# Gate-matrix to experts hand-over: early load of `xs`, last grid store left in flight, SBUF sides and store semaphores rearranged

A Trainium2 kernel in raw Bass, reviewed for correctness before it was run.

## The reference

~~~python
import jax
import jax.numpy as jnp
from jax import lax
import numpy as np
D_MODEL = 2048
BATCH = 1
SEQ = 512
DEPTH = 1
SB_HEADS = 16
SB_HEAD_DIM = 64
SB_WIDTH = SB_HEADS * SB_HEAD_DIM
SB_BLOCK = 128
RWKV_HEADS = 16
RWKV_HEAD_DIM = 64
RWKV_WIDTH = RWKV_HEADS * RWKV_HEAD_DIM
DECAY_LORA = 64
ICLR_LORA = 64
GATE_LORA = 160
N_SHIFT_MIX = 6
GN_EPS = 64e-5
IN_COLS = 3 * SB_WIDTH + 4 * RWKV_WIDTH + 2 * D_MODEL
IN_SPLITS = (SB_WIDTH, 2 * SB_WIDTH, 3 * SB_WIDTH,
             3 * SB_WIDTH + RWKV_WIDTH, 3 * SB_WIDTH + 2 * RWKV_WIDTH,
             3 * SB_WIDTH + 3 * RWKV_WIDTH, 3 * SB_WIDTH + 4 * RWKV_WIDTH,
             3 * SB_WIDTH + 4 * RWKV_WIDTH + D_MODEL)
PEER_HEADS = 8
PEER_TOPK = 16
N_KEYS = 128
N_EXPERTS = N_KEYS * N_KEYS
PEER_KEY_DIM = 256
PEER_CHUNK = 128
PLE_DIM = 256
LN_EPS = 1e-5
DEEPNORM_ALPHA = (2 * DEPTH) ** 0.25
DEEPNORM_BETA = (8 * DEPTH) ** -0.25
kernel_name = 'hybrid_stickbreak_rwkv7_peer_block'
def _layer_norm(x, g, b):
    xf = x.astype(jnp.float32)
    mu = jnp.mean(xf, axis=-1, keepdims=True)
    var = jnp.mean(jnp.square(xf - mu), axis=-1, keepdims=True)
    return ((xf - mu) * lax.rsqrt(var + LN_EPS) * g + b).astype(x.dtype)
def _shift_lerp(z, mu):
    prev = jnp.pad(z, ((0, 0), (1, 0), (0, 0)))[:, :-1]
    return z + (prev - z) * mu
def _stick_breaking_attention(q, k, v):
    b, t, h, dh = q.shape
    n_blocks = t // SB_BLOCK
    scale = dh ** -0.5
    q_blocks = q.reshape(b, n_blocks, SB_BLOCK, h, dh).transpose(1, 0, 3, 2, 4)
    k_t = k.transpose(0, 2, 1, 3)
    v_t = v.transpose(0, 2, 1, 3)
    key_pos = jnp.arange(t)
    starts = jnp.arange(n_blocks) * SB_BLOCK
    def block(args):
        q_blk, start = args
        z = jnp.einsum('bhqd,bhkd->bhqk', q_blk, k_t).astype(jnp.float32) * scale
        q_pos = start + jnp.arange(SB_BLOCK)
        causal = key_pos[None, :] < q_pos[:, None]
        log_keep = jnp.where(causal, jax.nn.log_sigmoid(-z), 0.0)
        log_later = lax.cumsum(log_keep, axis=3, reverse=True) - log_keep
        w = jnp.where(causal, jnp.exp(jax.nn.log_sigmoid(z) + log_later), 0.0)
        return jnp.einsum('bhqk,bhkd->bhqd', w.astype(v_t.dtype), v_t)
    out = lax.map(block, (q_blocks, starts))
    return out.transpose(1, 0, 3, 2, 4).reshape(b, t, h * dh)
def _rwkv7_scan(r, log_w, k, v, a_vec, b_vec):
    bsz, _, h, n = r.shape
    def step(state, inp):
        r_t, lw_t, k_t, v_t, a_t, b_t = inp
        sa = jnp.einsum('bhvk,bhk->bhv', state, a_t)
        state = (state * jnp.exp(lw_t)[:, :, None, :]
                 + sa[..., None] * b_t[:, :, None, :]
                 + v_t[..., None] * k_t[:, :, None, :])
        return state, jnp.einsum('bhvk,bhk->bhv', state, r_t)
    xs = tuple(z.astype(jnp.float32).transpose(1, 0, 2, 3) for z in (r, log_w, k, v, a_vec, b_vec))
    _, y = lax.scan(step, jnp.zeros((bsz, h, n, n), jnp.float32), xs)
    return y.transpose(1, 0, 2, 3)
def _rwkv7_time_mix(r_in, k_in, v_in, c_in, mu, w0, w_lora1, w_lora2, a0, a_lora1, a_lora2,
                    g_lora1, g_lora2, k_k, k_a, r_k, lnx_w, lnx_b):
    bsz, t, _ = r_in.shape
    def heads(z):
        return z.reshape(bsz, t, RWKV_HEADS, RWKV_HEAD_DIM)
    r = _shift_lerp(r_in, mu[0])
    k = _shift_lerp(k_in, mu[1])
    v = _shift_lerp(v_in, mu[2])
    xw = _shift_lerp(c_in, mu[3])
    xa = _shift_lerp(c_in, mu[4])
    xg = _shift_lerp(c_in, mu[5])
    w = -jax.nn.softplus(-(w0 + jnp.tanh(xw @ w_lora1) @ w_lora2)) - 0.5
    log_decay = -jnp.exp(w.astype(jnp.float32))
    a = jax.nn.sigmoid(a0 + (xa @ a_lora1) @ a_lora2)
    g = jax.nn.sigmoid(xg @ g_lora1) @ g_lora2
    kk = heads(k * k_k).astype(jnp.float32)
    kk = kk / jnp.maximum(jnp.sqrt(jnp.sum(kk * kk, axis=-1, keepdims=True)), 1e-12)
    k = k * (1.0 + (a - 1.0) * k_a)
    rh, kh, vh, ah = heads(r), heads(k), heads(v), heads(a)
    y = _rwkv7_scan(rh, heads(log_decay), kh, vh, -kk, kk * ah)
    mean = jnp.mean(y, axis=-1, keepdims=True)
    var = jnp.mean(jnp.square(y - mean), axis=-1, keepdims=True)
    y = ((y - mean) * lax.rsqrt(var + GN_EPS)).reshape(bsz, t, RWKV_WIDTH) * lnx_w + lnx_b
    bonus = jnp.sum(rh * kh * r_k, axis=-1, keepdims=True) * vh
    y = y.astype(r_in.dtype) + bonus.reshape(bsz, t, RWKV_WIDTH)
    return y * g
def _peer_ffn(x, w_q, sub_keys, expert_u, expert_v):
    bsz, t, d = x.shape
    q = (x @ w_q).reshape(bsz, t, PEER_HEADS, 2, PEER_KEY_DIM // 2)
    s = jnp.einsum('bthcd,cnd->bthcn', q, sub_keys).astype(jnp.float32)
    top_s, top_i = lax.top_k(s, PEER_TOPK)
    cand_s = top_s[..., 0, :, None] + top_s[..., 1, None, :]
    cand_i = top_i[..., 0, :, None] * N_KEYS + top_i[..., 1, None, :]
    cand_s = cand_s.reshape(bsz, t, PEER_HEADS, PEER_TOPK * PEER_TOPK)
    cand_i = cand_i.reshape(bsz, t, PEER_HEADS, PEER_TOPK * PEER_TOPK)
    best_s, best_pos = lax.top_k(cand_s, PEER_TOPK)
    expert_idx = jnp.take_along_axis(cand_i, best_pos, axis=-1)
    gate = jax.nn.softmax(best_s, axis=-1)
    n_chunks = (bsz * t) // PEER_CHUNK
    n_sel = PEER_HEADS * PEER_TOPK
    xs = x.reshape(n_chunks, PEER_CHUNK, d)
    idx = expert_idx.reshape(n_chunks, PEER_CHUNK, n_sel)
    gs = gate.reshape(n_chunks, PEER_CHUNK, n_sel).astype(x.dtype)
    def chunk(args):
        xc, ic, gc = args
        u = jnp.take(expert_u, ic, axis=0)
        act = jax.nn.gelu(jnp.einsum('cd,cjd->cj', xc, u), approximate=False) * gc
        return jnp.einsum('cj,cjd->cd', act, jnp.take(expert_v, ic, axis=0))
    return lax.map(chunk, (xs, idx, gs)).reshape(bsz, t, d)
def setup_inputs(seed: int = 0) -> dict:
    key = jax.random.key(seed)
    ks = jax.random.split(key, 32)
    f32 = jnp.float32
    L = DEPTH
    def nrm(k, shape, scale):
        return jax.random.normal(k, shape, f32) * scale
    return {
        'x': nrm(ks[0], (BATCH, SEQ, D_MODEL), 1.0),
        'p': nrm(ks[1], (DEPTH, BATCH, SEQ, PLE_DIM), 1.0),
        'w_in': nrm(ks[2], (L, D_MODEL, IN_COLS), D_MODEL ** -0.5),
        'rwkv_mu': jax.random.uniform(ks[3], (L, N_SHIFT_MIX, RWKV_WIDTH), f32),
        'rwkv_w0': jax.random.uniform(ks[4], (L, RWKV_WIDTH), f32, -2.0, 1.0),
        'rwkv_w_lora1': nrm(ks[5], (L, RWKV_WIDTH, DECAY_LORA), RWKV_WIDTH ** -0.5),
        'rwkv_w_lora2': nrm(ks[6], (L, DECAY_LORA, RWKV_WIDTH), 0.1 * DECAY_LORA ** -0.5),
        'rwkv_a0': nrm(ks[7], (L, RWKV_WIDTH), 0.1),
        'rwkv_a_lora1': nrm(ks[8], (L, RWKV_WIDTH, ICLR_LORA), RWKV_WIDTH ** -0.5),
        'rwkv_a_lora2': nrm(ks[9], (L, ICLR_LORA, RWKV_WIDTH), 0.5 * ICLR_LORA ** -0.5),
        'rwkv_g_lora1': nrm(ks[10], (L, RWKV_WIDTH, GATE_LORA), RWKV_WIDTH ** -0.5),
        'rwkv_g_lora2': nrm(ks[11], (L, GATE_LORA, RWKV_WIDTH), GATE_LORA ** -0.5),
        'rwkv_k_k': 0.85 + nrm(ks[12], (L, RWKV_WIDTH), 0.05),
        'rwkv_k_a': 1.0 + nrm(ks[13], (L, RWKV_WIDTH), 0.05),
        'rwkv_r_k': nrm(ks[14], (L, RWKV_HEADS, RWKV_HEAD_DIM), 0.1),
        'rwkv_lnx_w': 1.0 + nrm(ks[15], (L, RWKV_WIDTH), 0.02),
        'rwkv_lnx_b': nrm(ks[16], (L, RWKV_WIDTH), 0.02),
        'w_up_a': nrm(ks[17], (L, SB_WIDTH, D_MODEL), SB_WIDTH ** -0.5),
        'w_up_b': nrm(ks[18], (L, RWKV_WIDTH, D_MODEL), RWKV_WIDTH ** -0.5),
        'w_o': nrm(ks[19], (L, D_MODEL, D_MODEL), DEEPNORM_BETA * D_MODEL ** -0.5),
        'ln1_w': 1.0 + nrm(ks[20], (L, D_MODEL), 0.02),
        'ln1_b': nrm(ks[21], (L, D_MODEL), 0.02),
        'peer_w_q': nrm(ks[22], (L, D_MODEL, PEER_HEADS * PEER_KEY_DIM), D_MODEL ** -0.5),
        'peer_sub_keys': nrm(ks[23], (L, 2, N_KEYS, PEER_KEY_DIM // 2), (PEER_KEY_DIM // 2) ** -0.5),
        'peer_u': nrm(ks[24], (L, N_EXPERTS, D_MODEL), D_MODEL ** -0.5),
        'peer_v': nrm(ks[25], (L, N_EXPERTS, D_MODEL), DEEPNORM_BETA),
        'ple_w_gate': nrm(ks[26], (L, D_MODEL, D_MODEL), D_MODEL ** -0.5),
        'ple_w_proj': nrm(ks[27], (L, PLE_DIM, D_MODEL), DEEPNORM_BETA * PLE_DIM ** -0.5),
        'ln2_w': 1.0 + nrm(ks[28], (L, D_MODEL), 0.02),
        'ln2_b': nrm(ks[29], (L, D_MODEL), 0.02),
    }
def reference(x, p, w_in, rwkv_mu, rwkv_w0, rwkv_w_lora1, rwkv_w_lora2, rwkv_a0, rwkv_a_lora1,
              rwkv_a_lora2, rwkv_g_lora1, rwkv_g_lora2, rwkv_k_k, rwkv_k_a, rwkv_r_k, rwkv_lnx_w,
              rwkv_lnx_b, w_up_a, w_up_b, w_o, ln1_w, ln1_b, peer_w_q, peer_sub_keys, peer_u, peer_v,
              ple_w_gate, ple_w_proj, ln2_w, ln2_b):
    bsz, t, _ = x.shape
    for i in range(DEPTH):
        proj = x @ w_in[i]
        sb_q, sb_k, sb_v, rw_r, rw_k, rw_v, rw_c, gate_a, gate_b = jnp.split(proj, IN_SPLITS, axis=-1)
        y_a = _stick_breaking_attention(
            sb_q.reshape(bsz, t, SB_HEADS, SB_HEAD_DIM),
            sb_k.reshape(bsz, t, SB_HEADS, SB_HEAD_DIM),
            sb_v.reshape(bsz, t, SB_HEADS, SB_HEAD_DIM)) @ w_up_a[i]
        y_b = _rwkv7_time_mix(
            rw_r, rw_k, rw_v, rw_c, rwkv_mu[i], rwkv_w0[i], rwkv_w_lora1[i], rwkv_w_lora2[i],
            rwkv_a0[i], rwkv_a_lora1[i], rwkv_a_lora2[i], rwkv_g_lora1[i], rwkv_g_lora2[i],
            rwkv_k_k[i], rwkv_k_a[i], rwkv_r_k[i], rwkv_lnx_w[i], rwkv_lnx_b[i]) @ w_up_b[i]
        mixed = (jax.nn.sigmoid(gate_a) * y_a + jax.nn.sigmoid(gate_b) * y_b) @ w_o[i]
        x = _layer_norm(DEEPNORM_ALPHA * x + mixed, ln1_w[i], ln1_b[i])
        ffn = _peer_ffn(x, peer_w_q[i], peer_sub_keys[i], peer_u[i], peer_v[i])
        ple = jax.nn.sigmoid(x @ ple_w_gate[i]) * (p[i] @ ple_w_proj[i])
        x = _layer_norm(DEEPNORM_ALPHA * x + ffn + ple, ln2_w[i], ln2_b[i])
    return x
_drawn_inputs = setup_inputs
def setup_inputs(seed=0):
    import zlib
    import numpy as np
    out = dict(_drawn_inputs(seed))
    spreads = {}
    factors = {'rwkv_w_lora1': 4.77,
     'rwkv_w_lora2': 4.732,
     'rwkv_k_k': 4.881,
     'rwkv_lnx_w': 3.706,
     'rwkv_lnx_b': 4.149,
     'ln2_w': 2.735,
     'ln2_b': 2.851}
    for name, (base, spread) in spreads.items():
        noise = np.random.default_rng([zlib.crc32(name.encode()), seed]).standard_normal(out[name].shape)
        drawn = base * np.exp(spread * noise) if base else spread * noise
        out[name] = jnp.asarray(drawn.astype(out[name].dtype))
    for name, factor in factors.items():
        out[name] = (out[name] * factor).astype(out[name].dtype)
    return out
~~~

## The kernel before

This version passed the check below.

Parts that the change does not touch are left out, as marked.

~~~python
import itertools
import math
from contextlib import ExitStack
import concourse.bass as bass
from concourse import mybir
P = 128
T = 512
D = 2048
KT = D // P
NB = T // P
IN_COLS = 11264
F32 = mybir.dt.float32
F32R = mybir.dt.float32r
U32 = mybir.dt.uint32
ALU = mybir.AluOpType
ACT = mybir.ActivationFunctionType
AX = mybir.AxisListType.X
def semaphores(nc, ctx, prefix):
    made = []
    def sem(name):
        made.append(nc.alloc_semaphore(prefix + name))
        return made[-1]
# ... lines 23 to 27 left out
class Steps:
    def __init__(self, eng_sem, first, names):
        self.sem, self.first, self.names = eng_sem, first, names.split()
    def at(self, turn, name):
# ... lines 32 to 59 left out
def split(act, dve, part, whole, hi, lo, done):
    if part == "hi":
        return act.activation(hi, whole, ACT.Copy).then_inc(done, 1)
    return dve.tensor_tensor(lo, whole, hi.bitcast(F32), ALU.subtract).then_inc(done, 1)
def product(pe, out, lhs, rhs, first, last):
    for n, (a, b) in enumerate(((0, 0), (0, 1), (1, 0))):
        mm = pe.matmul(out, lhs[a], rhs[b], start=(first and n == 0), stop=(last and n == 2))
    return mm
TURNED = IN_COLS // P
def turn_view(expert_u):
    return expert_u.rearrange("o (b g i) (a j) -> (o b) a i g j", g=4, i=32, a=4)
def turn(dve, out, raw, q):
    return dve.transpose(out.rearrange("p c (g i) -> p g c i", i=32),
                         raw[:, :, q * P:(q + 1) * P].rearrange("p g (c i) -> p g c i", i=32))
def project_in(nc, x, w_in, proj_t, expert_u, turned_d):
    GW = 256
    NQ = IN_COLS // P
    Q = 4
# ... lines 78 to 80 left out
    with ExitStack() as ctx:
        sem = semaphores(nc, ctx, "a_")
        def sb(name, shape, dt=F32):
            return ctx.enter_context(nc.sbuf_tensor("a_" + name, shape, dt))
# ... lines 85 to 92 left out
        ps = ctx.enter_context(nc.psum_tensor("a_ps", [P, 8, T], F32))
# ... lines 94 to 115 left out
        def _(sp):
# ... lines 117 to 121 left out
            def store(g, u, dst):
                for o in out_done:
                    sp.wait_ge(o, g + 3)
                sp.dma_start(dst, ob[u][:, :, :]).then_inc(stored[u], 16)
            def load_u(q, r):
                for z in range(4):
                    src = uv[q, z] if isinstance(q, int) else uv[bass.ds(q, 1), z].rearrange("b i g j -> (b i) g j")
# ... lines 129 to 217 left out
L = 64
NC = T // L
HD = 64
W = 1024
MB = W // P
H = W // HD
OFF_R = 3 * W
PARAMS = ["rwkv_w0", "rwkv_a0", "rwkv_k_k", "rwkv_k_a", "rwkv_r_k", "rwkv_lnx_w", "rwkv_lnx_b"]
DECAY = -math.exp(-0.5)
def rwkv_prepare(nc, proj_t, rwkv_mu, vecs, w_lora1, w_lora2, a_lora1, a_lora2, g_lora1, g_lora2,
# ... lines 228 to 230 left out
    with ExitStack() as ctx:
        def sb(name, shape, dt=F32):
            return ctx.enter_context(nc.sbuf_tensor("b_" + name, shape, dt))
        sem = semaphores(nc, ctx, "b_")
        ident = sb("ident", [P, P])
        ones = sb("ones", [P, P])
# ... lines 237 to 266 left out
        ps = ctx.enter_context(nc.psum_tensor("b_ps", [P, 8, T], F32))
# ... lines 268 to 272 left out
        NV = 6 + len(PARAMS)
# ... lines 274 to 298 left out
        def stores(sp, m):
            sp.wait_ge(s["act"], ac_.at(m, "gate"))
            sp.dma_start(gate_d[m], gs[:, :]).then_inc(s["st_g"], 16)
            sp.wait_ge(s["dve"], dv_.at(m, "bonus"))
            sp.dma_start(ar_d[:, :, m].rearrange("c p j -> p c j"), ar[:, :, :, :].rearrange("p c a l -> p c (a l)"))\
# ... lines 304 to 312 left out
        def _(sp):
            sp.dma_start(rows[0:6 * MB, :], rwkv_mu.rearrange("o i (m p) -> (o i m) p", p=P)).then_inc(s["rows_in"], 16)
            for n, vec in enumerate(vecs):
                sp.dma_start(rows[(6 + n) * MB:(7 + n) * MB, :], vec).then_inc(s["rows_in"], 16)
            for t, d in ((w1, w_lora1), (a1, a_lora1), (g1, g_lora1)):
                sp.dma_start(t[:, :, :], d.rearrange("o (m p) c -> p (o m) c", p=P)).then_inc(s["wl_in"], 16)
# ... lines 319 to 343 left out
        def _(pe):
            pe.wait_ge(s["const"], 13)
            pe.wait_ge(s["rows_in"], 16 * (1 + len(PARAMS)))
            pe.transpose(ps[:, 7, 0:NV * MB], rows[:, :], ident[0:NV * MB, 0:NV * MB]).then_inc(s["pe"], 1)
            pe.wait_ge(s["wl_in"], 16 * 7)
            for m in range(MB):
# ... lines 350 to 531 left out
def rwkv_scan(nc, ar_d, bk_t_d, g_d, v_d, decay_d, wt_d, y_d):
    with ExitStack() as ctx:
        def sb(name, shape, dt=F32):
            return ctx.enter_context(nc.sbuf_tensor("s_" + name, shape, dt))
        sem = semaphores(nc, ctx, "s_")
        ar = [sb(f"ar{u}", [P, MB, 2 * L]) for u in range(2)]
        bkt = [sb(f"bkt{u}", [P, MB, P]) for u in range(2)]
# ... lines 539 to 546 left out
        ps = ctx.enter_context(nc.psum_tensor("s_ps", [P, 8, T], F32))
# ... lines 548 to 557 left out
        X, U, Y, S = (bank_pair(n) for n in range(4))
# ... lines 559 to 586 left out
        def _(pe):
            with pe.Fori(0, NC // 2) as i:
                for u in range(2):
# ... lines 590 to 602 left out
                    for half in range(2):
                        if half == 0:
                            pe.wait_ge(dv_.sem, dv_.at(n, "x0"))
                        else:
                            pe.wait_ge(ac_.sem, ac_.at(n, "x1"))
                        pe.sem_inc(seq, 1)
                        for h in range(8 * half, 8 * half + 8):
# ... lines 610 to 633 left out
        def _(act):
# ... lines 635 to 638 left out
            with act.Fori(0, NC // 2) as i:
                for u in range(2):
                    c = Turn(act, ac_, i * 2 + u)
                    act.wait_ge(pe_.sem, pe_.at(c.turn, "x1"))
                    c.mark("x1", act.copy(xs[:, 8:16, :].rearrange("p h j -> p (h j)"), X[0:L, hw:2 * hw]))
                    act.wait_ge(pe_.sem, pe_.at(c.turn, "u1"))
# ... lines 645 to 680 left out
NPAIR = MB
EXP_LN_SET = 6
def attention_and_inverse(nc, proj_t, at_d, g_d, wt_d):
# ... lines 684 to 686 left out
    TOTAL = sum(width)
    with ExitStack() as ctx:
        def sb(name, shape, dt=F32):
            return ctx.enter_context(nc.sbuf_tensor("d_" + name, shape, dt))
        sem = semaphores(nc, ctx, "d_")
        ident = sb("ident", [P, P])
        tri = sb("tri", [P, P])
# ... lines 694 to 701 left out
        ps = ctx.enter_context(nc.psum_tensor("d_ps", [P, 8, T], F32))
# ... lines 703 to 712 left out
        block = ctx.enter_context(nc.Block())
        def dram(p, first):
            if isinstance(p, int):
                return pv[first + p]
# ... lines 717 to 751 left out
        def _(pool):
# ... lines 753 to 758 left out
            def causal(tile, done):
                pool.affine_select(out=tile[:, :, 0:P], in_=tile[:, :, 0:P], compare_op=ALU.is_gt, fill=0.0,
                                   base=0, pattern=[[0, NB], [1, P]], channel_multiplier=-1).then_inc(done, 1)
            def first(p, e):
                pool.wait_ge(sum_done[e], p + 1)
                pool.wait_ge(ln_done[e], p + 1)
# ... lines 765 to 837 left out
        def _(act):
            def scale(p, b):
                act.wait_ge(qkv_in[b], (p - b) * 24 + 48)
                act.activation(qs[b][:, :], qkv[b][:, 0, :], ACT.Copy, scale=HD ** -0.5).then_inc(scaled, 1)
            def first(p, e, b):
                if e == 0:
                    act.wait_ge(v_turned, p + 1)
# ... lines 845 to 889 left out
GN_EPS = 64e-5
LN_EPS = 1e-5
ALPHA = 2 ** 0.25
GATE_A, GATE_B = 7 * MB, 7 * MB + KT
def rwkv_finish(nc, y_d, cols_d, bonus_d, gate_d, yb2):
    with ExitStack() as ctx:
        def sb(name, shape, dt=F32):
            return ctx.enter_context(nc.sbuf_tensor("e_" + name, shape, dt))
        sem = semaphores(nc, ctx, "e_")
        ident = sb("ident", [P, P])
        y = sb("y", [P, NB, W])
# ... lines 901 to 906 left out
        ps = ctx.enter_context(nc.psum_tensor("e_ps", [P, 8, T], F32))
# ... lines 908 to 916 left out
        def _(sp):
# ... lines 918 to 921 left out
            sp.dma_start(bonus[:, :, :], bonus_d.rearrange("m p t -> p m t")).then_inc(rest_in, 16)
            sp.dma_start(gate[:, :, :], gate_d.rearrange("m p t -> p m t")).then_inc(rest_in, 16)
        @block.vector
        def _(dve):
# ... lines 926 to 976 left out
def mix(nc, proj_t, at_d, yb2, w_up_a, w_up_b, mixed):
    GB, GW, G = 2, 256, D // 256
    UNITS = 2 * KT
    with ExitStack() as ctx:
        def sb(name, shape, dt=F32):
            return ctx.enter_context(nc.sbuf_tensor("m_" + name, shape, dt))
        sem = semaphores(nc, ctx, "m_")
        at2 = [sb(f"at{p}", [P, MB, T], F32R) for p in range(2)]
        raw = [sb(f"raw{q}", [P, MB, GW]) for q in range(4)]
# ... lines 986 to 988 left out
        ps = ctx.enter_context(nc.psum_tensor("m_ps", [P, 8, T], F32))
# ... lines 990 to 999 left out
        def _(sp):
# ... lines 1001 to 1008 left out
            for g in range(G):
# ... lines 1010 to 1018 left out
                for s in range(2):
                    sp.dma_start(gt[g % 2][:, s, :, :], gv[s][g]).then_inc(gt_in[g % 2], 16)
        @block.tensor
        def _(pe):
# ... lines 1023 to 1091 left out
class Norm:
    def __init__(self, nc, ctx, prefix, sem, early=False):
        self.rings = NB if early else 2
        self.early = early
        self.stats = [ctx.enter_context(nc.sbuf_tensor(f"{prefix}_stats{u}", [P, 4, 6], F32)) for u in range(self.rings)]
        self.mv = [ctx.enter_context(nc.sbuf_tensor(f"{prefix}_mv{u}", [P, 3], F32)) for u in range(self.rings)]
# ... lines 1098 to 1137 left out
def out_project(nc, mixed, w_o, x, ln_w, ln_b, x1_d):
    GW, G = 512, D // 512
    KQ = 4
    PIECES = G * (KT // KQ)
    with ExitStack() as ctx:
        def sb(name, shape, dt=F32):
            return ctx.enter_context(nc.sbuf_tensor("o_" + name, shape, dt))
        sem = semaphores(nc, ctx, "o_")
        ident = sb("ident", [P, P])
        raw = [sb(f"raw{u}", [P, KQ, GW]) for u in range(3)]
# ... lines 1148 to 1151 left out
        ps = ctx.enter_context(nc.psum_tensor("o_ps", [P, 8, T], F32))
# ... lines 1153 to 1162 left out
        def _(sp):
# ... lines 1164 to 1172 left out
            for n in range(NB):
                sp.wait_ge(norm.steps.sem, norm.steps.at(n, "shift"))
                sp.dma_start(x1_d[n * P:(n + 1) * P, :], res[:, n, :]).then_inc(stored, 16)
            sp.wait_ge(stored, 16 * NB)
        @block.tensor
# ... lines 1178 to 1264 left out
PH = 8
TOPK = 16
NKEY = 128
LEAST = -3.0e38
SEL = PH * TOPK
PD = 256
FOLD = 4
FEW = P // FOLD
FETCH = P + FEW
DENSE = T - FETCH
JOBS = SEL + SEL // FOLD
KEPT = 3
def route(nc, x2, w_q, sub_keys, p_in, w_gate, w_proj, x1_d, found, gates, fetch_idx, fetch_gates, base_d, xs_d):
    GW = 256
    NJ = 2 * PH
    CW, CG, KQ, KP = 512, D // 512, 4, PD // P
    PIECE = KT // KQ + 1
    NR = CG * PIECE
    with ExitStack() as ctx:
        def sb(name, shape, dt=F32):
            return ctx.enter_context(nc.sbuf_tensor("f_" + name, shape, dt))
        sem = semaphores(nc, ctx, "f_")
        ident = sb("ident", [P, P])
        keys = sb("keys", [P, 2, P])
# ... lines 1289 to 1309 left out
        ps = ctx.enter_context(nc.psum_tensor("f_ps", [P, 8, T], F32))
# ... lines 1311 to 1386 left out
        def _(sp):
# ... lines 1388 to 1398 left out
            def load_x1(g):
                for n in range(NB):
                    if g >= 1:
                        sp.wait_ge(based, (g - 1) * NB + n + 1)
                    sp.dma_start(x1c[n][:, :], x1_d[n * P:(n + 1) * P, g * CW:(g + 1) * CW]).then_inc(x1c_in[n], 16)
            def store_base(g):
                for n in range(NB):
# ... lines 1406 to 1408 left out
            for r in range(NR):
# ... lines 1410 to 1413 left out
                g, kq = divmod(r, PIECE)
                sp.dma_start(raw_piece(r), pjv[g] if kq == PIECE - 1 else gv[g, kq]).then_inc(piece_in[r % 4], 16)
                if kq == PIECE - 1 and g >= 1:
                    store_base(g - 1)
# ... lines 1418 to 1420 left out
            for f in range(FOLD):
                rows, cols = slice(f * FEW, (f + 1) * FEW), slice(f * SEL // FOLD, (f + 1) * SEL // FOLD)
                sp.dma_start(fetch_idx[1][rows, :], few_idx[:, cols]).then_inc(few_moved, 16)
                sp.dma_start(fetch_gates[1][rows, :], few_gates[:, cols]).then_inc(few_moved, 16)
            sp.wait_ge(few_moved, 32 * FOLD)
            sp.wait_ge(xs_stored, 16 * 32)
# ... lines 1427 to 1544 left out
        def _(dve):
# ... lines 1546 to 1561 left out
            for h in range(PH):
# ... lines 1563 to 1591 left out
                for i in range(2):
                    c.mark(f"sum{i}", dve.tensor_reduce(found[i][:, :, h * TOPK:(h + 1) * TOPK],
                                                        match[i][:, :, :].rearrange("p (n k) a -> p n k a", k=TOPK),
                                                        AX, ALU.add))
                dve.wait_ge(hd.sem, hd.at(h, "sum1"))
                here = slice(h * TOPK, (h + 1) * TOPK)
                c.mark("index", dve.scalar_tensor_tensor(fetch_idx[0][:, here], found[0][:, 0, here], float(NKEY),
                                                         found[1][:, 0, here], ALU.mult, ALU.add))
                c.mark("index_few", dve.scalar_tensor_tensor(few_idx[:, here], found[0][0:FEW, 1, here], float(NKEY),
                                                             found[1][0:FEW, 1, here], ALU.mult, ALU.add))
            c = Turn(dve, sm, 0)
            b3 = best[:, :, :, :].rearrange("p n h k -> p (n h) k")
            sums = total[:, :, :].rearrange("p n h -> p (n h)")
            over = [P, NB * PH, TOPK]
            c.then("first", dve.tensor_copy(sums, b3[:, :, 0]))
            c.mark("less", dve.tensor_tensor(b3, b3, sums.unsqueeze(2).broadcast_to(over), ALU.subtract))
            dve.wait_ge(exped, 1)
            c.then("sum", dve.tensor_reduce(sums, b3, AX, ALU.add))
            c.then("inverse", dve.reciprocal(sums, sums))
            c.mark("gate", dve.tensor_tensor(gates[:, :, :].rearrange("p n (h k) -> p (n h) k", k=TOPK), b3,
                                             sums.unsqueeze(2).broadcast_to(over), ALU.mult))
            c.mark("gate_first", dve.tensor_tensor(fetch_gates[0][:, :].rearrange("p (h k) -> p h k", k=TOPK),
                                                   best[:, 0, :, :], total[:, 0, :].unsqueeze(2)
                                                   .broadcast_to([P, PH, TOPK]), ALU.mult))
            c.mark("gate_few", dve.tensor_tensor(
                few_gates[:, :].rearrange("p (h k) -> p h k", k=TOPK), best[0:FEW, 1, :, :],
                total[0:FEW, 1, :].unsqueeze(2).broadcast_to([FEW, PH, TOPK]), ALU.mult))
def gate_matrix(nc, found, gates, gate_d):
    QUAD = 4
    NQ = P // QUAD
    SKIP = (FETCH - P) // QUAD
    UNITS = DENSE // QUAD
    RING = 4
    with ExitStack() as ctx:
        def sb(name, shape, dt=F32):
            return ctx.enter_context(nc.sbuf_tensor("g_" + name, shape, dt))
        sem = semaphores(nc, ctx, "g_")
        ident = sb("ident", [P, P])
        iota = sb("iota", [P, NKEY], mybir.dt.int32)
        iota_f = sb("iota_f", [P, NKEY])
        by_choice = [sb(f"by_choice{n}", [P, 3, P]) for n in range(NB - 1)]
        left = [sb(f"left{r}", [P, QUAD, NKEY]) for r in range(RING)]
        right = [sb(f"right{r}", [P, QUAD, NKEY]) for r in range(RING)]
        grid = [sb(f"grid{u}", [P, NKEY, P]) for u in range(2)]
        ps = ctx.enter_context(nc.psum_tensor("g_ps", [P, 8, T], F32))
        const, named, turned, kept = sem("const"), sem("named"), sem("turned"), sem("kept")
        ones_made, made, grid_kept = sem("ones_made"), sem("made"), sem("grid_kept")
        grid_stored = [sem(f"grid_stored{u}") for u in range(2)]
        block = ctx.enter_context(nc.Block())
        @block.gpsimd
        def _(pool):
            c = Setup(pool, const)
            c.identity(ident)
            c.step(pool.iota(iota[:, :], pattern=[[1, NKEY]], base=0, channel_multiplier=0))
            assert c.n == 3
        @block.sync
        def _(sp):
            gv = gate_d.rearrange("b n t -> n b t")
            for n in range(NB - 1):
                sp.wait_ge(grid_kept, NQ * (n + 1) - SKIP)
                first = FETCH - P if n == 0 else 0
                t = P * (n + 1) - FETCH
                sp.dma_start(gv[:, :, t + first:t + P], grid[n % 2][:, :, first:P]).then_inc(grid_stored[n % 2], 16)
            for u in range(2):
                sp.wait_ge(grid_stored[u], 16 * ((NB - u) // 2))
        @block.tensor
        def _(pe):
            pe.wait_ge(const, 2)
            for n in range(NB - 1):
                for i, z in enumerate((found[0], found[1], gates)):
                    t = pe.transpose(ps[:, n, i * P:(i + 1) * P], z[:, n + 1, :], ident[:, :])
                t.then_inc(turned, 1)
            for u in range(UNITS):
                pe.wait_ge(ones_made, u + 1)
                if u >= RING:
                    pe.wait_ge(grid_kept, u - RING + 1)
                for i in range(QUAD):
                    mm = pe.matmul(ps[:, 4 + u % RING, i * P:(i + 1) * P], left[u % RING][:, i, :],
                                   right[u % RING][:, i, :], start=True, stop=True)
                mm.then_inc(made, 1)
        @block.scalar
        def _(act):
            for n in range(NB - 1):
                act.wait_ge(turned, n + 1)
                act.copy(by_choice[n][:, :, :].rearrange("p c t -> p (c t)"), ps[:, n, 0:3 * P]).then_inc(kept, 1)
            for u in range(UNITS):
                n, v = divmod(u + SKIP, NQ)
                act.wait_ge(made, u + 1)
                if n >= 2 and v == 0:
                    act.wait_ge(grid_stored[n % 2], 16 * (n // 2))
                act.copy(grid[n % 2][:, :, v * QUAD:(v + 1) * QUAD],
                         ps[:, 4 + u % RING, :].rearrange("p (i b) -> p b i", b=NKEY)).then_inc(grid_kept, 1)
        @block.vector
        def _(dve):
            dve.wait_ge(const, 3)
            dve.tensor_copy(iota_f[:, :], iota[:, :]).then_inc(named, 1)
            dve.wait_ge(named, 1)
            for u in range(UNITS):
                n, v = divmod(u + SKIP, NQ)
                dve.wait_ge(kept, n + 1)
                if u >= RING:
                    dve.wait_ge(made, u - RING + 1)
                for i in range(QUAD):
                    t = v * QUAD + i
                    first, second, gate = (by_choice[n][:, c, t:t + 1] for c in range(3))
                    dve.tensor_scalar(left[u % RING][:, i, :], iota_f[:, :], second, gate, ALU.is_equal, ALU.mult)
                    ins = dve.tensor_scalar(right[u % RING][:, i, :], iota_f[:, :], first, None, ALU.is_equal)
                ins.then_inc(ones_made, 1)
def experts(nc, x1_d, xs_d, gate_d, fetch_idx, fetch_gates, expert_u, turned_d, expert_v, yt, yt_last, y_fetch):
    STEPS = NKEY
    GRP, Q = 4, 4
    GROUPS = STEPS // GRP
    CH, ADDED = KT, KT - KEPT
    HB = 2
    YB = 8 - HB - KEPT
    AR, RR, UR, VR, WR = 7, 4, 3, 2, 3
    SLOTS = (1, 2, 3, 5, 6, 7, 9, 10, 11, 13)
    with ExitStack() as ctx:
        def sb(name, shape, dt=F32):
            return ctx.enter_context(nc.sbuf_tensor("h_" + name, shape, dt))
        sem = semaphores(nc, ctx, "h_")
        xs = [sb(f"xs{p}", [P, KT, DENSE], F32R) for p in range(2)]
        u_raw = [sb(f"u_raw{r}", [P, D // 2]) for r in range(UR)]
        u_turn = [sb(f"u_turn{r}", [P, Q, P]) for r in range(2)]
        ut = [[sb(f"ut{p}{r}", [P, Q, P], F32R) for r in range(WR)] for p in range(2)]
        v_raw = [sb(f"v_raw{r}", [P, GRP, Q * P]) for r in range(VR)]
        v = [[sb(f"v{p}{r}", [P, GRP, P], F32R) for r in range(WR)] for p in range(2)]
        a = [[sb(f"a{p}{r}", [P, DENSE], F32R) for r in range(AR)] for p in range(2)]
        hid, gt = yt_last[0], yt_last[1:]
        rows = [sb(f"rows{r}", [P, D]) for r in range(RR)]
        x1 = [sb(f"x1_{n}", [P, D]) for n in ("first", "few")]
        acts = sb("acts", [P, JOBS])
        ps = ctx.enter_context(nc.psum_tensor("h_ps", [P, 8, T], F32))
        xs_in, x1_in = sem("xs_in"), sem("x1_in")
        u_in = [sem(f"u_in{r}") for r in range(UR)]
        v_in = [sem(f"v_in{r}") for r in range(VR)]
        gt_in = [sem(f"gt_in{r}") for r in range(2)]
        row_in = [sem(f"row_in{r}") for r in range(RR)]
        u_turned, u_hi, u_lo, h_used = sem("u_turned"), sem("u_hi"), sem("u_lo"), sem("h_used")
        gelu_done, a_gated, a_hi, a_lo = sem("gelu_done"), sem("a_gated"), sem("a_hi"), sem("a_lo")
        v_hi, v_lo, y_made, y_added, y_kept = sem("v_hi"), sem("v_lo"), sem("y_made"), sem("y_added"), sem("y_kept")
        cleared, row_used, dot_gelu, dot_act = sem("cleared"), sem("row_used"), sem("dot_gelu"), sem("dot_act")
        block = ctx.enter_context(nc.Block())
        uv = turn_view(expert_u)
        u_rows, v_rows = (z.rearrange("o e d -> (o e) d") for z in (expert_u, expert_v))
        vv = expert_v.rearrange("o (b g n) (c d) -> (o g) c n b d", b=GRP, n=P, c=Q)
        last = STEPS + GRP
        def block_of(s):
            return s % GRP * GROUPS + s // GRP
        def is_raw(s):
            return block_of(s) >= TURNED
        raw_before = [sum(is_raw(z) for z in range(s)) for s in range(STEPS + 1)]
        in_before = [sum(64 if is_raw(z // 2) else 16 for z in range(h % UR, h + 1, UR)) for h in range(2 * STEPS)]
        def job(j):
            few = j % 5 == 4
            return int(few), j // 5 if few else j // 5 * 4 + j % 5
        def use(r):
            if r == 0 or r == 2 * JOBS - 1:
# ... lines 1750 to 1757 left out
        def u_quarter(s, q):
            if is_raw(s):
                return u_turn[q % 2][:, :, :]
            h = 2 * s + q // 2
            return u_raw[h % UR][:, q % 2 * Q * P:(q % 2 + 1) * Q * P].rearrange("p (c e) -> p c e", e=P)
        @block.sync
        def _(sp):
            def load_u(h):
                s = h // 2
                if h >= UR:
                    sp.wait_ge(u_lo, 2 * (h - UR) + 2)
                b = block_of(s)
                half = slice(h % 2 * (Q * P // 2), (h % 2 + 1) * (Q * P // 2))
                if is_raw(s):
                    for z in range(4):
                        sp.dma_start(u_raw[h % UR][32 * z:32 * z + 32, :].rearrange("p (g f) -> p g f", g=4),
                                     uv[b, z][:, :, half]).then_inc(u_in[h % UR], 16)
                else:
                    sp.dma_start(u_raw[h % UR][:, :].rearrange("p (c e) -> p c e", e=P),
                                 turned_d[b][:, h % 2 * KT // 2:(h % 2 + 1) * KT // 2, :]).then_inc(u_in[h % UR], 16)
            def load_gate(s):
                sp.dma_start(gt[s % 2][:, :], gate_d[block_of(s)]).then_inc(gt_in[s % 2], 16)
            def load_v(s):
                sp.dma_start(v_raw[s % VR][:, :, :], vv[s // GRP, s % GRP]).then_inc(v_in[s % VR], 16)
            load_u(0)
            for h in range(2):
                sp.dma_start(xs[h][:, :, :].bitcast(F32), xs_d[h]).then_inc(xs_in, 16)
            load_u(1)
            load_u(2)
            sp.dma_start(x1[0][:, :], x1_d[0:P, :]).then_inc(x1_in, 16)
            for f in range(FOLD):
                sp.dma_start(x1[1][f * FEW:(f + 1) * FEW, :], x1_d[P:FETCH, :]).then_inc(x1_in, 16)
            load_gate(0)
            load_gate(1)
            load_u(3)
            for s in range(last):
                if 2 <= s + 1 < STEPS:
                    sp.wait_ge(a_gated, s)
                    load_gate(s + 1)
                t = s - GRP + 2
                if s >= GRP - 2 and t < STEPS:
                    if t >= VR:
                        sp.wait_ge(v_lo, Q * (t - VR) + Q)
                    load_v(t)
                for h in range(2 * s + 4, 2 * s + 6):
                    if h < 2 * STEPS:
                        load_u(h)
        @block.tensor
        def _(pe):
            pe.wait_ge(xs_in, 32)
            for s in range(last):
                for q in range(Q):
                    if s < STEPS:
                        n = Q * s + q
                        pe.wait_ge(u_lo, n + 1)
                        if q == 0 and s >= HB:
                            pe.wait_ge(gelu_done, s - HB + 1)
                        for k in range(Q):
                            d = Q * q + k
                            mm = product(pe, ps[:, s % HB, 0:DENSE], [ut[h][n % WR][:, k, :] for h in range(2)],
                                         [z[:, d, :] for z in xs], d == 0, d == KT - 1)
                        mm.then_inc(h_used, 1)
                    if s >= GRP:
                        y = Q * (s - GRP) + q
                        group, c = divmod(y, CH)
                        bank, n = bank_of(y)
                        pe.wait_ge(v_lo, y + 1)
                        if c < ADDED and n >= YB:
                            pe.wait_ge(y_added, n - YB + 1)
                        for b in range(GRP):
                            e = s // GRP * GRP - GRP + b
                            if s % GRP == 0 and q == 0:
                                pe.wait_ge(a_lo, e + 1)
                            mm = product(pe, ps[:, bank, 0:DENSE], [v[h][y % WR][:, b, :] for h in range(2)],
                                         [z[e % AR][:, :] for z in a], b == 0 and (c < ADDED or group == 0),
                                         b == GRP - 1 and (c < ADDED or group == GROUPS - 1))
                        mm.then_inc(y_made, 1)
        @block.scalar
        def _(act):
            def u_half(s, q):
# ... lines 1838 to 1840 left out
                else:
                    act.wait_ge(u_in[h % UR], in_before[h])
                if n >= WR:
                    act.wait_ge(h_used, n - WR + 1)
                split(nc.scalar, nc.vector, "hi", u_quarter(s, q), ut[0][n % WR][:, :, :], None, u_hi)
            def v_half(s, q):
                y = Q * s + q
                act.wait_ge(v_in[s % VR], 16 * (s // VR + 1))
                if y >= WR:
                    act.wait_ge(y_made, y - WR + 1)
                split(nc.scalar, nc.vector, "hi", v_raw[s % VR][:, :, q * P:(q + 1) * P], v[0][y % WR][:, :, :], None,
                      v_hi)
            def hidden(s):
                act.wait_ge(h_used, Q * s + Q)
                if s >= 1:
                    act.wait_ge(a_lo, s)
                act.activation(hid[:, :], ps[:, s % HB, 0:DENSE], ACT.Gelu).then_inc(gelu_done, 1)
            def hidden_half(s):
                act.wait_ge(a_gated, s + 1)
                if s >= AR:
                    act.wait_ge(y_made, Q * GRP * ((s - AR) // GRP + 1))
                split(nc.scalar, nc.vector, "hi", hid[:, :], a[0][s % AR][:, :], None, a_hi)
            def choice(j):
# ... lines 1864 to 1887 left out
        def _(dve):
            def turn_u(s, q):
                if not is_raw(s):
                    return
                h = 2 * s + q // 2
                dve.wait_ge(u_in[h % UR], in_before[h])
                if Q * s + q >= 2:
                    dve.wait_ge(u_lo, Q * s + q - 1)
# ... lines 1896 to 1924 left out
            def use_row(r):
                of_u, j = use(r)
                few = job(j)[0]
                dve.wait_ge(row_in[r % RR], 16 * (r // RR + 1))
                if of_u:
                    dve.tensor_tensor_reduce(rows[r % RR][:, :], rows[r % RR][:, :], x1[few][:, :], 1.0, 0.0, ALU.mult,
# ... lines 1931 to 1943 left out
            dve.wait_ge(cleared, 2)
            dve.wait_ge(x1_in, 16 + 16 * FOLD)
            for s in range(last):
                for q in range(Q):
# ... lines 1948 to 1953 left out
                    if q == 0 and 1 <= s <= STEPS:
                        hidden_rest(s - 1)
                    if n >= Q * GRP + 1:
                        add(n - Q * GRP - 1)
                    t, z = divmod(n + WR, Q)
                    if t < STEPS:
                        u_rest(t, z)
                    t, z = divmod(n - Q * GRP + WR, Q)
                    if 0 <= t < STEPS:
                        v_rest(t, z)
# ... lines 1964 to 1967 left out
            dve.wait_ge(y_made, Q * STEPS)
            dve.wait_ge(a_lo, STEPS)
            for i in range(KEPT):
                dve.tensor_copy(yt_last[i][:, :], ps[:, HB + YB + i, 0:DENSE]).then_inc(y_kept, 1)
            dve.wait_ge(y_kept, KEPT)
            dve.wait_ge(y_added, ADDED * GROUPS)
            dve.wait_ge(row_used, 2 * JOBS)
        @block.gpsimd
        def _(pool):
            pool.wait_ge(xs_in, 32)
            for r in range(2 * JOBS):
                if r >= RR:
                    pool.wait_ge(row_used, r - RR + 1)
                of_u, j = use(r)
                few, c = job(j)
                pool.indirect_dma_start(rows[r % RR][:, :], None, u_rows if of_u else v_rows,
                                        bass.IndirectOffsetOnAxis(ap=fetch_idx[few][:, c:c + 1], axis=0))\
                    .then_inc(row_in[r % RR], 16)
def finish(nc, yt, yt_last, y_first, y_few, base_d, ln_w, ln_b, out_d):
    with ExitStack() as ctx:
        def sb(name, shape, dt=F32):
            return ctx.enter_context(nc.sbuf_tensor("r_" + name, shape, dt))
        sem = semaphores(nc, ctx, "r_")
        ident = sb("ident", [P, P])
        fold = sb("fold", [P, FEW])
# ... lines 1993 to 1995 left out
        ps = ctx.enter_context(nc.psum_tensor("r_ps", [P, 8, T], F32))
# ... lines 1997 to 2060 left out
def build(nc, a, out):
    def dram(name, shape):
        return nc.dram_tensor(name, shape, F32, kind="Internal").ap()
# ... lines 2064 to 2072 left out
    vecs = [a[n].rearrange("o (m e) j -> (o m) (e j)", e=2) if n == "rwkv_r_k" else
            a[n].rearrange("o (m p) -> (o m) p", p=P) for n in PARAMS]
    project_in(nc, a["x"], a["w_in"], proj_t, a["peer_u"], turned_d)
    rwkv_prepare(nc, proj_t, a["rwkv_mu"], vecs, a["rwkv_w_lora1"], a["rwkv_w_lora2"], a["rwkv_a_lora1"],
                 a["rwkv_a_lora2"], a["rwkv_g_lora1"], a["rwkv_g_lora2"],
                 ar_d, bk_t_d, g_d, v_d, bonus_d, gate_d, cols_d, decay_d)
    attention_and_inverse(nc, proj_t, at_d, g_d, wt_d)
    rwkv_scan(nc, ar_d, bk_t_d, g_d, v_d, decay_d, wt_d, y_d)
    with ExitStack() as ctx:
        widths = (("first", SEL), ("few", SEL // FOLD))
        fetch_idx = [ctx.enter_context(nc.sbuf_tensor(f"idx_{n}", [P, c], U32)) for n, c in widths]
        fetch_gates = [ctx.enter_context(nc.sbuf_tensor(f"gates_{n}", [P, c], F32)) for n, c in widths]
        with ExitStack() as ctx_choice:
            found = [ctx_choice.enter_context(nc.sbuf_tensor(f"found{i}", [P, NB, SEL], F32)) for i in range(2)]
            gates = ctx_choice.enter_context(nc.sbuf_tensor("gates", [P, NB, SEL], F32))
            with ExitStack() as ctx_mixed:
                with ExitStack() as ctx_yb:
                    yb2 = [ctx_yb.enter_context(nc.sbuf_tensor(f"yb_{p}", [P, MB, T], F32R, side="right"))
                           for p in ("hi", "lo")]
                    rwkv_finish(nc, y_d, cols_d, bonus_d, gate_d, yb2)
                    mixed = [ctx_mixed.enter_context(nc.sbuf_tensor(f"mixed_{p}", [P, KT, T], F32R))
                             for p in ("hi", "lo")]
                    mix(nc, proj_t, at_d, yb2, a["w_up_a"], a["w_up_b"], mixed)
                out_project(nc, mixed, a["w_o"], a["x"], a["ln1_w"], a["ln1_b"], x1_d)
                route(nc, mixed, a["peer_w_q"], a["peer_sub_keys"], a["p"], a["ple_w_gate"], a["ple_w_proj"], x1_d,
                      found, gates, fetch_idx, fetch_gates, base_d, xs_d)
            gate_matrix(nc, found, gates, sums_d)
        yt = ctx.enter_context(nc.sbuf_tensor("yt", [P, KT - KEPT, DENSE], F32))
        yt_last = [ctx.enter_context(nc.sbuf_tensor(f"yt_last{i}", [P, DENSE], F32)) for i in range(KEPT)]
        y_fetch = [ctx.enter_context(nc.sbuf_tensor(f"y_{n}", [P, D], F32)) for n, _ in widths]
        experts(nc, x1_d, xs_d, sums_d, fetch_idx, fetch_gates, a["peer_u"], turned_d, a["peer_v"], yt, yt_last, y_fetch)
        finish(nc, yt, yt_last, *y_fetch, base_d, a["ln2_w"], a["ln2_b"], out)
INPUTS = ["x", "p", "w_in", "rwkv_mu", "rwkv_w0", "rwkv_w_lora1", "rwkv_w_lora2", "rwkv_a0", "rwkv_a_lora1",
          "rwkv_a_lora2", "rwkv_g_lora1", "rwkv_g_lora2", "rwkv_k_k", "rwkv_k_a", "rwkv_r_k", "rwkv_lnx_w",
          "rwkv_lnx_b", "w_up_a", "w_up_b", "w_o", "ln1_w", "ln1_b", "peer_w_q", "peer_sub_keys", "peer_u",
          "peer_v", "ple_w_gate", "ple_w_proj", "ln2_w", "ln2_b"]
def kernel(**inputs):
    import numpy as np
    import concourse.bacc as bacc
    from concourse.bass_utils import run_bass_kernel_spmd
    nc = bacc.Bacc("TRN2", target_bir_lowering=False, num_devices=1)
    arrays, a = {}, {}
    for name in INPUTS:
        arrays[f"in_{name}"] = np.ascontiguousarray(inputs[name])
        a[name] = nc.dram_tensor(f"in_{name}", arrays[f"in_{name}"].shape, F32, kind="ExternalInput").ap()
    out = nc.dram_tensor("out", (1, T, D), F32, kind="ExternalOutput").ap()
# ... lines 2119 to 2121 left out
~~~

## The change

The change overlaps the end of `gate_matrix` with the start of `experts`. The transposed activations `xs` are now loaded during `gate_matrix`, and the third grid store is no longer awaited there: it signals `last_stored`, which `experts` waits on only before touching `gate_d` or the SBUF that the grid held. `grid_last` sits on the right side of SBUF, and `v_raw`, `rows` and `x1` take its place afterwards. Weight loads and the first hidden products can therefore start while that store drains.

~~~diff
--- before.py
+++ after.py
@@ -1615,9 +1615,9 @@
                                                    .broadcast_to([P, PH, TOPK]), ALU.mult))
             c.mark("gate_few", dve.tensor_tensor(
                 few_gates[:, :].rearrange("p (h k) -> p h k", k=TOPK), best[0:FEW, 1, :, :],
                 total[0:FEW, 1, :].unsqueeze(2).broadcast_to([FEW, PH, TOPK]), ALU.mult))
-def gate_matrix(nc, found, gates, gate_d):
+def gate_matrix(nc, found, gates, gate_d, grid_last, last_stored, xs_d, xs):
     QUAD = 4
     NQ = P // QUAD
     SKIP = (FETCH - P) // QUAD
     UNITS = DENSE // QUAD
@@ -1631,13 +1631,13 @@
         iota_f = sb("iota_f", [P, NKEY])
         by_choice = [sb(f"by_choice{n}", [P, 3, P]) for n in range(NB - 1)]
         left = [sb(f"left{r}", [P, QUAD, NKEY]) for r in range(RING)]
         right = [sb(f"right{r}", [P, QUAD, NKEY]) for r in range(RING)]
-        grid = [sb(f"grid{u}", [P, NKEY, P]) for u in range(2)]
+        grid = [grid_last, sb("grid", [P, NKEY, P])]
         ps = ctx.enter_context(nc.psum_tensor("g_ps", [P, 8, T], F32))
         const, named, turned, kept = sem("const"), sem("named"), sem("turned"), sem("kept")
         ones_made, made, grid_kept = sem("ones_made"), sem("made"), sem("grid_kept")
-        grid_stored = [sem(f"grid_stored{u}") for u in range(2)]
+        grid_stored, xs_in = sem("grid_stored"), sem("xs_in")
         block = ctx.enter_context(nc.Block())
         @block.gpsimd
         def _(pool):
             c = Setup(pool, const)
@@ -1646,15 +1646,18 @@
             assert c.n == 3
         @block.sync
         def _(sp):
             gv = gate_d.rearrange("b n t -> n b t")
+            for h in range(2):
+                sp.dma_start(xs[h][:, :, :].bitcast(F32), xs_d[h]).then_inc(xs_in, 16)
             for n in range(NB - 1):
                 sp.wait_ge(grid_kept, NQ * (n + 1) - SKIP)
                 first = FETCH - P if n == 0 else 0
                 t = P * (n + 1) - FETCH
-                sp.dma_start(gv[:, :, t + first:t + P], grid[n % 2][:, :, first:P]).then_inc(grid_stored[n % 2], 16)
-            for u in range(2):
-                sp.wait_ge(grid_stored[u], 16 * ((NB - u) // 2))
+                sp.dma_start(gv[:, :, t + first:t + P], grid[n % 2][:, :, first:P])\
+                  .then_inc(last_stored if n == NB - 2 else grid_stored, 16)
+            sp.wait_ge(xs_in, 32)
+            sp.wait_ge(grid_stored, 16 * (NB - 2))
         @block.tensor
         def _(pe):
             pe.wait_ge(const, 2)
             for n in range(NB - 1):
@@ -1677,9 +1680,9 @@
             for u in range(UNITS):
                 n, v = divmod(u + SKIP, NQ)
                 act.wait_ge(made, u + 1)
                 if n >= 2 and v == 0:
-                    act.wait_ge(grid_stored[n % 2], 16 * (n // 2))
+                    act.wait_ge(grid_stored, 16 * (n - 1))
                 act.copy(grid[n % 2][:, :, v * QUAD:(v + 1) * QUAD],
                          ps[:, 4 + u % RING, :].rearrange("p (i b) -> p b i", b=NKEY)).then_inc(grid_kept, 1)
         @block.vector
         def _(dve):
@@ -1696,9 +1699,9 @@
                     first, second, gate = (by_choice[n][:, c, t:t + 1] for c in range(3))
                     dve.tensor_scalar(left[u % RING][:, i, :], iota_f[:, :], second, gate, ALU.is_equal, ALU.mult)
                     ins = dve.tensor_scalar(right[u % RING][:, i, :], iota_f[:, :], first, None, ALU.is_equal)
                 ins.then_inc(ones_made, 1)
-def experts(nc, x1_d, xs_d, gate_d, fetch_idx, fetch_gates, expert_u, turned_d, expert_v, yt, yt_last, y_fetch):
+def experts(nc, x1_d, xs, gate_d, last_stored, fetch_idx, fetch_gates, expert_u, turned_d, expert_v, yt, yt_last, y_fetch):
     STEPS = NKEY
     GRP, Q = 4, 4
     GROUPS = STEPS // GRP
     CH, ADDED = KT, KT - KEPT
@@ -1706,24 +1709,23 @@
     YB = 8 - HB - KEPT
     AR, RR, UR, VR, WR = 7, 4, 3, 2, 3
     SLOTS = (1, 2, 3, 5, 6, 7, 9, 10, 11, 13)
     with ExitStack() as ctx:
-        def sb(name, shape, dt=F32):
-            return ctx.enter_context(nc.sbuf_tensor("h_" + name, shape, dt))
+        def sb(name, shape, dt=F32, side="left"):
+            return ctx.enter_context(nc.sbuf_tensor("h_" + name, shape, dt, side=side))
         sem = semaphores(nc, ctx, "h_")
-        xs = [sb(f"xs{p}", [P, KT, DENSE], F32R) for p in range(2)]
         u_raw = [sb(f"u_raw{r}", [P, D // 2]) for r in range(UR)]
         u_turn = [sb(f"u_turn{r}", [P, Q, P]) for r in range(2)]
         ut = [[sb(f"ut{p}{r}", [P, Q, P], F32R) for r in range(WR)] for p in range(2)]
-        v_raw = [sb(f"v_raw{r}", [P, GRP, Q * P]) for r in range(VR)]
+        v_raw = [sb(f"v_raw{r}", [P, GRP, Q * P], side="right") for r in range(VR)]
         v = [[sb(f"v{p}{r}", [P, GRP, P], F32R) for r in range(WR)] for p in range(2)]
         a = [[sb(f"a{p}{r}", [P, DENSE], F32R) for r in range(AR)] for p in range(2)]
         hid, gt = yt_last[0], yt_last[1:]
-        rows = [sb(f"rows{r}", [P, D]) for r in range(RR)]
-        x1 = [sb(f"x1_{n}", [P, D]) for n in ("first", "few")]
+        rows = [sb(f"rows{r}", [P, D], side="right") for r in range(RR)]
+        x1 = [sb(f"x1_{n}", [P, D], side="right") for n in ("first", "few")]
         acts = sb("acts", [P, JOBS])
         ps = ctx.enter_context(nc.psum_tensor("h_ps", [P, 8, T], F32))
-        xs_in, x1_in = sem("xs_in"), sem("x1_in")
+        x1_in = sem("x1_in")
         u_in = [sem(f"u_in{r}") for r in range(UR)]
         v_in = [sem(f"v_in{r}") for r in range(VR)]
         gt_in = [sem(f"gt_in{r}") for r in range(2)]
         row_in = [sem(f"row_in{r}") for r in range(RR)]
@@ -1778,13 +1780,11 @@
             def load_gate(s):
                 sp.dma_start(gt[s % 2][:, :], gate_d[block_of(s)]).then_inc(gt_in[s % 2], 16)
             def load_v(s):
                 sp.dma_start(v_raw[s % VR][:, :, :], vv[s // GRP, s % GRP]).then_inc(v_in[s % VR], 16)
-            load_u(0)
-            for h in range(2):
-                sp.dma_start(xs[h][:, :, :].bitcast(F32), xs_d[h]).then_inc(xs_in, 16)
-            load_u(1)
-            load_u(2)
+            for h in range(UR):
+                load_u(h)
+            sp.wait_ge(last_stored, 16)
             sp.dma_start(x1[0][:, :], x1_d[0:P, :]).then_inc(x1_in, 16)
             for f in range(FOLD):
                 sp.dma_start(x1[1][f * FEW:(f + 1) * FEW, :], x1_d[P:FETCH, :]).then_inc(x1_in, 16)
             load_gate(0)
@@ -1803,9 +1803,8 @@
                     if h < 2 * STEPS:
                         load_u(h)
         @block.tensor
         def _(pe):
-            pe.wait_ge(xs_in, 32)
             for s in range(last):
                 for q in range(Q):
                     if s < STEPS:
                         n = Q * s + q
@@ -1973,9 +1972,9 @@
             dve.wait_ge(y_added, ADDED * GROUPS)
             dve.wait_ge(row_used, 2 * JOBS)
         @block.gpsimd
         def _(pool):
-            pool.wait_ge(xs_in, 32)
+            pool.wait_ge(last_stored, 16)
             for r in range(2 * JOBS):
                 if r >= RR:
                     pool.wait_ge(row_used, r - RR + 1)
                 of_u, j = use(r)
@@ -2095,13 +2094,17 @@
                     mix(nc, proj_t, at_d, yb2, a["w_up_a"], a["w_up_b"], mixed)
                 out_project(nc, mixed, a["w_o"], a["x"], a["ln1_w"], a["ln1_b"], x1_d)
                 route(nc, mixed, a["peer_w_q"], a["peer_sub_keys"], a["p"], a["ple_w_gate"], a["ple_w_proj"], x1_d,
                       found, gates, fetch_idx, fetch_gates, base_d, xs_d)
-            gate_matrix(nc, found, gates, sums_d)
+            sem = semaphores(nc, ctx, "x_")
+            last_stored = sem("last_stored")
+            xs = [ctx.enter_context(nc.sbuf_tensor(f"xs{p}", [P, KT, DENSE], F32R, side="right")) for p in range(2)]
+            with nc.sbuf_tensor("grid_last", [P, NKEY, P], F32, side="right") as grid_last:
+                gate_matrix(nc, found, gates, sums_d, grid_last, last_stored, xs_d, xs)
         yt = ctx.enter_context(nc.sbuf_tensor("yt", [P, KT - KEPT, DENSE], F32))
         yt_last = [ctx.enter_context(nc.sbuf_tensor(f"yt_last{i}", [P, DENSE], F32)) for i in range(KEPT)]
         y_fetch = [ctx.enter_context(nc.sbuf_tensor(f"y_{n}", [P, D], F32)) for n, _ in widths]
-        experts(nc, x1_d, xs_d, sums_d, fetch_idx, fetch_gates, a["peer_u"], turned_d, a["peer_v"], yt, yt_last, y_fetch)
+        experts(nc, x1_d, xs, sums_d, last_stored, fetch_idx, fetch_gates, a["peer_u"], turned_d, a["peer_v"], yt, yt_last, y_fetch)
         finish(nc, yt, yt_last, *y_fetch, base_d, a["ln2_w"], a["ln2_b"], out)
 INPUTS = ["x", "p", "w_in", "rwkv_mu", "rwkv_w0", "rwkv_w_lora1", "rwkv_w_lora2", "rwkv_a0", "rwkv_a_lora1",
           "rwkv_a_lora2", "rwkv_g_lora1", "rwkv_g_lora2", "rwkv_k_k", "rwkv_k_a", "rwkv_r_k", "rwkv_lnx_w",
           "rwkv_lnx_b", "w_up_a", "w_up_b", "w_o", "ln1_w", "ln1_b", "peer_w_q", "peer_sub_keys", "peer_u",
~~~

## The check

The check is the build for the chip, then a run in the instruction-level simulator with its race detector on. The run must end, and the outputs must be finite and agree with the reference within bounds. The ways it can end:

A. it passes
B. a data race: two accesses to the same memory (SBUF, PSUM or DRAM) that nothing orders, a PSUM bank conflict among them
C. a semaphore race: a wait that different increments can meet, or an increment or clear that is not ordered with a wait and can change what the wait sees
D. deadlock or hang: instructions wait on each other for ever, whether the build finds the cycle, the simulator stops, or the run times out
E. NaN or inf turns up in an output or on the way
F. wrong values: finite, but they differ from the reference by more than the check allows
G. a read of memory that was never written or still holds another tile's data, or an access out of bounds
H. the build refuses the kernel: no space, an operand or instruction that the hardware rules do not allow, or a check of the builder such as low-precision accumulation
I. the chip stops the program with an error

## The review, before the run

**Store semaphore in `gate_matrix` (least trusted).** The loop has three trips, n = 0, 1, 2. Trips 0 and 2 use `grid[0]`, which is `grid_last`; trip 1 uses the left-hand grid.

Before the change each grid had its own semaphore. Now n = 0 and n = 1 both increment `grid_stored`, by `last_stored if n == NB - 2 else grid_stored`. The Scalar engine, before it overwrites `grid[0]` for n = 2, runs `act.wait_ge(grid_stored, 16 * (n - 1))`, which is a wait for 16. It needs the store of n = 0 to have finished.

SKIP is 8 and NQ is 32. SP issues store 0 at `grid_kept` 24 and store 1 at 56. Between the two it waits on `grid_kept` only, never on store 0. The Scalar engine reaches its wait after its 56th copy, which is exactly what releases store 1. So both stores can be in flight at that wait, and 32 increments can arrive for a wait of 16.

Part of each can meet the wait while store 0 still reads `grid_last`. The Trainium skill's DMA page says completion is not FIFO per issuing engine and asks for one semaphore per in-flight slot.

Timing does not close this. Store 0 moves about 6.3 MB in 384-byte runs, against 32 units of compute, so it may often finish first, but nothing orders it. The other DMA rings visible here (`u_in`, `v_in`, `row_in`, `piece_in`) have a semaphore per slot; shared ones such as `x1_in` are awaited in full. If the detector takes increments only in observed order, this could slip through.

**Final waits.** `sp.wait_ge(grid_stored, 16 * (NB - 2))` is 32, the full total, so it is safe. `last_stored` gets a single +16, and SP and GpSimd both wait for 16. It belongs to the outer context, so the clean-up of the `g_` semaphores does not include it.

**`grid_last` reused in flight.** The right side holds `xs` (45,056 B), then `grid_last` (65,536 B). Its successors are `v_raw` 16,384 + `rows` 32,768 + `x1` 16,384 = 65,536 B, exactly the same range.
- `x1` and `v_raw` are filled by SP after `sp.wait_ge(last_stored, 16)`.
- `rows` is filled by GpSimd after `pool.wait_ge(last_stored, 16)`.
- The three early `load_u` calls write `u_raw` on the left.
- The left side in `experts` totals about 101,504 B and the right 110,592 B. The sum, 212,096 B, equals the old footprint, and the left does not reach into the grid.

**Space.** `gate_matrix` needs about 206,080 B, under the limit of about 208 KiB. `finish` now keeps `xs` alive; about 127 KB remains for it, which should be ample, though its tiles are partly hidden. Left and right frees nest in order.

**DRAM.** `gate_d` is read only by SP, and `load_gate(0)` follows the `last_stored` wait. Stores 0 and 1 are awaited in full. `xs_d` is complete at `sp.wait_ge(xs_stored, 16 * 32)` in `route`. The three grid stores cover columns 0–96, 96–224 and 224–352, which are disjoint.

**`xs` readiness.** SP waits `xs_in` for 32 before `gate_matrix` ends. The phase boundary, which earlier hand-overs such as `found` already rely on, orders the Tensor engine's reads, so dropping its own wait is safe.

**Deadlock.** SP issues the `xs` loads without waiting. `load_u(h)` for h < 3 has no wait. `last_stored` depends only on a store already issued. No cycle was found.

**PSUM and numerics.** Banks, matmul flags, dtypes and arithmetic are unchanged.

Chances: A 0.18, B 0.06, C 0.69, D 0.01, E 0.01, F 0.01, G 0.01, H 0.03, I 0.00.

Forecast: C.

## The result

The version failed with a semaphore race.

~~~text
SemaphoreRace: Activation (I-10722) waits for semaphore $108 g_grid_stored >= 16, which can be met by SP (I-10057) (incremented it to 16) and also by SP (I-10059) (incremented it to 32): on hardware the wait may pass after either.
~~~

## The repair

A later version passed the same check. Against the failing version:

~~~diff
--- before.py
+++ after.py
@@ -1630,39 +1630,40 @@
         iota = sb("iota", [P, NKEY], mybir.dt.int32)
         iota_f = sb("iota_f", [P, NKEY])
         by_choice = [sb(f"by_choice{n}", [P, 3, P]) for n in range(NB - 1)]
         left = [sb(f"left{r}", [P, QUAD, NKEY]) for r in range(RING)]
         right = [sb(f"right{r}", [P, QUAD, NKEY]) for r in range(RING)]
         grid = [grid_last, sb("grid", [P, NKEY, P])]
         ps = ctx.enter_context(nc.psum_tensor("g_ps", [P, 8, T], F32))
         const, named, turned, kept = sem("const"), sem("named"), sem("turned"), sem("kept")
         ones_made, made, grid_kept = sem("ones_made"), sem("made"), sem("grid_kept")
-        grid_stored, xs_in = sem("grid_stored"), sem("xs_in")
+        grid_stored, xs_in = [sem(f"grid_stored{n}") for n in range(NB - 2)], sem("xs_in")
         block = ctx.enter_context(nc.Block())
         @block.gpsimd
         def _(pool):
             c = Setup(pool, const)
             c.identity(ident)
             c.step(pool.iota(iota[:, :], pattern=[[1, NKEY]], base=0, channel_multiplier=0))
             assert c.n == 3
         @block.sync
         def _(sp):
             gv = gate_d.rearrange("b n t -> n b t")
             for h in range(2):
                 sp.dma_start(xs[h][:, :, :].bitcast(F32), xs_d[h]).then_inc(xs_in, 16)
             for n in range(NB - 1):
                 sp.wait_ge(grid_kept, NQ * (n + 1) - SKIP)
                 first = FETCH - P if n == 0 else 0
                 t = P * (n + 1) - FETCH
                 sp.dma_start(gv[:, :, t + first:t + P], grid[n % 2][:, :, first:P])\
-                  .then_inc(last_stored if n == NB - 2 else grid_stored, 16)
+                  .then_inc(last_stored if n == NB - 2 else grid_stored[n], 16)
             sp.wait_ge(xs_in, 32)
-            sp.wait_ge(grid_stored, 16 * (NB - 2))
+            for stored in grid_stored:
+                sp.wait_ge(stored, 16)
         @block.tensor
         def _(pe):
             pe.wait_ge(const, 2)
             for n in range(NB - 1):
                 for i, z in enumerate((found[0], found[1], gates)):
                     t = pe.transpose(ps[:, n, i * P:(i + 1) * P], z[:, n + 1, :], ident[:, :])
                 t.then_inc(turned, 1)
             for u in range(UNITS):
                 pe.wait_ge(ones_made, u + 1)
@@ -1675,19 +1676,19 @@
         @block.scalar
         def _(act):
             for n in range(NB - 1):
                 act.wait_ge(turned, n + 1)
                 act.copy(by_choice[n][:, :, :].rearrange("p c t -> p (c t)"), ps[:, n, 0:3 * P]).then_inc(kept, 1)
             for u in range(UNITS):
                 n, v = divmod(u + SKIP, NQ)
                 act.wait_ge(made, u + 1)
                 if n >= 2 and v == 0:
-                    act.wait_ge(grid_stored, 16 * (n - 1))
+                    act.wait_ge(grid_stored[n - 2], 16)
                 act.copy(grid[n % 2][:, :, v * QUAD:(v + 1) * QUAD],
                          ps[:, 4 + u % RING, :].rearrange("p (i b) -> p b i", b=NKEY)).then_inc(grid_kept, 1)
         @block.vector
         def _(dve):
             dve.wait_ge(const, 3)
             dve.tensor_copy(iota_f[:, :], iota[:, :]).then_inc(named, 1)
             dve.wait_ge(named, 1)
             for u in range(UNITS):
                 n, v = divmod(u + SKIP, NQ)
~~~

## Why

**The fault.** `gate_matrix` makes three grid stores, n = 0, 1, 2 (`NB` is 4). The failing version sends the first two to one semaphore with `.then_inc(last_stored if n == NB - 2 else grid_stored, 16)`. Trips 0 and 1 each add 16 to `grid_stored`, and trip 2 goes to `last_stored`.

The Scalar engine must not refill `grid[0]` for n = 2 until store 0 has finished reading it. It guards this with `act.wait_ge(grid_stored, 16 * (n - 1))`, which is a wait for 16. `SKIP` is 8, `NQ` is 32 and `UNITS` is 88. So `n >= 2 and v == 0` holds exactly once, at u = 56. This is the only wait of the Scalar engine on `grid_stored`, hence the wait the tool names.

**Order of events.** SP issues store 0 once `grid_kept` reaches 24 and store 1 once it reaches 56. Between the two it waits on `grid_kept` only, never on store 0. Copy u = 55 brings `grid_kept` to 56, which releases store 1, and the next grid copy on the Scalar engine is u = 56, with the wait in front of it. Store 1 can therefore be in flight before that wait is met, and store 0 may be in flight as well.

The semaphore can then receive 32 increments from two stores in flight, while the wait asks for 16. Only the two stores increment it. The run brought it to 16 with I-10057 and to 32 with I-10059, two SP instructions whose numbers leave room for the one wait between the stores. The message says the wait can be met by either.

**Why the earlier version was clean.** It had a semaphore per grid. `grid_stored[0]` took stores 0 and 2, and store 2 is issued only at `grid_kept` 88, after copies that follow the wait. Only store 0 could meet the wait for 16.

**The repair.** `grid_stored` becomes a list of `NB - 2` = 2 semaphores. Store n signals `grid_stored[n]`, and the Scalar engine waits on `grid_stored[n - 2]`, which for n = 2 is store 0's own. That semaphore receives 16 increments in all, so 16 means that the whole of store 0 has landed. The conditional expression does not index the list at n = 2, since `last_stored` is chosen there.

This is a cure: it creates the missing order between store 0's reads and the Scalar engine's writes. The loop `for stored in grid_stored:` replaces a final wait for 32 that was itself sound, because only both full stores could meet it. It had to change with the split. No line of the repair serves another purpose.

The repaired version keeps the early `xs` loads, the reuse of `grid_last` and the `last_stored` hand-over, and it passes, so those parts satisfy this check.

**Not settled.** The message shows that the wait is ambiguous. It does not show that store 0 was still running when the wait passed, nor that any value would have come out wrong in that run.

## On a chip

Yes, it could do harm: if increments of store 1 help to meet the wait while store 0 is still reading `grid_last`, the Scalar engine starts to refill that grid. Its copies for v = 0 to 7 fall in grid columns 0 to 31, which store 0 does not read; from v = 8 on they fall in columns that it does read, so if it is still running then, columns 0 to 95 of `gate_d` may receive gates meant for later tokens, and nothing in the kernel's code would report it. This rests on the Trainium skill's DMA page, which says that completion is not FIFO per issuing engine and that two DMAs sharing one semaphore can pass an early wait, and on the code; how often store 0 would really be that late is not shown.

## The review in hindsight

The review forecast C and named the right wait. The deciding step was to ask what SP waits on between the two stores: "Between the two it waits on `grid_kept` only, never on store 0." It then counted that the 56th copy both releases store 1 and brings the Scalar engine to its wait, so that "32 increments can arrive for a wait of 16". The tool's message states the same ambiguity.

It also weighed timing and refused to take it as order, although store 0 has a head start of 32 units. It rightly separated the final wait for 32, which is the full total, from the partial wait for 16. The places it closed, such as the reuse of `grid_last` and the dropped `xs_in` waits, stayed as they were in the version that passed.

## What to carry to other kernels

When semaphores are merged or renumbered, list for every wait all increments that can be issued before it is met. If their total exceeds the wait's value and nothing orders them, the wait does not name one DMA. A wait for the full total of those increments does not have this ambiguity; for a wait for part of them, check that no DMA beyond those it counts can be issued until those have finished, or give each DMA in flight its own semaphore. Issue order on one engine does not supply that order, as the Trainium skill's DMA page says.
